# A change to a kernel

A Trainium2 kernel in raw Bass. Each change is traced through the code before it is run; then its result is given, and at the end why.

## The inputs

From the reference program:

~~~python
D_MODEL = 1024
BATCH = 1
SEQ = 512
DEPTH = 2
GRID_W = 64
CTX_LEN = 256
N_EVEN = (DEPTH + 1) // 2
N_ODD = DEPTH // 2
RMS_EPS = 1e-6
POOL_WIDTH = D_MODEL // 2
POOL_WINDOWS = (2, 4, 8, 16)
POOL_GROUP = POOL_WIDTH // len(POOL_WINDOWS)
HG_WIDTH = D_MODEL // 2
HG_HEAD_DIM = 128
HG_HEADS = HG_WIDTH // HG_HEAD_DIM
HG_CHUNK = 64
AB_IN = POOL_WIDTH + 5 * HG_WIDTH
AB_MIX = POOL_WIDTH + HG_WIDTH
ATT_HEAD_DIM = 128
ATT_HEADS = D_MODEL // ATT_HEAD_DIM
ATT_KV_HEADS = 2
ATT_GROUP = ATT_HEADS // ATT_KV_HEADS
ATT_IN = (ATT_HEADS + 2 * ATT_KV_HEADS) * ATT_HEAD_DIM
Q_BLOCK = 128
ROPE_THETA = 10000.0
FFN_HIDDEN = ((8 * D_MODEL + 3 * 256 - 1) // (3 * 256)) * 256
F32 = jnp.float32
N_A_LAYERS = DEPTH // 2
N_B_LAYERS = DEPTH - N_A_LAYERS
GATED_NORM_EPS = 1e-5
SSM_EXPAND = 2
SSM_D_INNER = SSM_EXPAND * D_MODEL
SSM_HEAD_DIM = 64
SSM_N_HEADS = SSM_D_INNER // SSM_HEAD_DIM
SSM_N_GROUPS = 8
SSM_D_STATE = 128
SSM_CONV = 4
SSM_CHUNK = 128
FFN_DIM = 2816
def setup_inputs(seed=0):
    out = dict(first_inputs(seed))
    for name, value in second_inputs(seed + 1).items():
        if name != "x":
            out[name + "_2"] = value
    return out
def setup_inputs(seed=0):
    import zlib
    import numpy as np
    out = dict(_drawn_inputs(seed))
    spreads = {}
    factors = {'norm_g': 2.796,
     'hg_lower': 8.0,
     'hg_onorm_g': 8.0,
     'att_qnorm_g': 8.0,
     'att_knorm_g': 8.0,
     'a_norm_2': 4.427,
     'ssm_conv_b_2': 4.906,
     'ssm_d_2': 200.0,
     'ssm_norm_2': 6.759,
     'kv_norm_2': 8.0,
     'b_norm_2': 8.0,
     'ffn_norm_2': 6.104}
    for name, (base, spread) in spreads.items():
        noise = np.random.default_rng([zlib.crc32(name.encode()), seed]).standard_normal(out[name].shape)
        drawn = base * np.exp(spread * noise) if base else spread * noise
        out[name] = __import__('jax').numpy.asarray(drawn.astype(out[name].dtype))
    for name, factor in factors.items():
        out[name] = (out[name] * factor).astype(out[name].dtype)
    return out
~~~

## The kernel

This version passes the check below. Parts that the changes do not touch are left out, as marked.

~~~python
import numpy as np
import concourse.bass as bass
from concourse import mybir
from contextlib import ExitStack
P = 128
D = 1024
ND = D // P
TL, TC = 512, 256
TA = TL + TC
HID = 2816
NH = HID // P
EPS = 1e-6
GEPS = 1e-5
RAW, SPL = 4, 2
KC = 11
NBANK = 4
# ... lines 17 to 21 left out
NG = 8
NSH = 32
SCALE = float(P) ** -0.5
# ... lines 25 to 27 left out
for _name, _w in (("ada_b", 96), ("norm_g", 64), ("pool_scale", 4), ("hg_lower", 16), ("onorm", 1), ("qn", 1), ("kn", 1),
                  ("a_norm", 8), ("conv_w", 128), ("conv_b", 32), ("ssm_norm", 16), ("d_skip", 16), ("kv_norm", 8),
                  ("b_norm", 8), ("ffn_norm", 16), ("ffn_conv", 264), ("final_norm", 8), ("dt_bias", 1), ("a_log", 1), ("c", 16)):
    VEC[_name] = (_n, _w)
    _n += _w
# ... lines 33 to 39 stand in the diff
NCST = _n
STOP = None
LN_EXP = "natural_log_exp_and_others"
def upto(taken, n, seed=0):
    return taken[0], taken[1] + n + seed
class Counts:
    def __init__(self, make):
        self.make, self.sems, self.at = make, {}, {}
# ... lines 48 to 53 left out
def build(nc, xT, ctxT, cvec, vecs, cst, ada0n, ada0, ada1, w_ab_in, w_ab_out, w_pool, w_f0u, w_f0d, w_att_in, w_att_out,
# ... lines 55 to 58 left out
    with ctx:
# ... lines 60 to 69 left out
        K = 1024
# ... lines 71 to 81 left out
        ones = seq("ones", [P, P])
        ident = seq("ident", [P, P])
# ... lines 84 to 86 left out
        epsv = seq("epsv", [P, 4])
# ... lines 88 to 93 left out
        ps = [two[i // 2][:, 512 * (i % 2):512 * (i % 2) + 512] for i in range(8)]
        def V(name, i=0, n=1):
            a, w = VEC[name]
            return vec[:, a + i:a + i + n]
# ... lines 98 to 100 left out
        def arena(name, shape, off, dt=f32):
            return at(name, shape, A0 + off, dt)
# ... lines 103 to 112 left out
        cnt = Counts(lambda n: ctx.enter_context(nc.semaphore(n)))
# ... lines 114 to 117 left out
        mm_free = cnt.take("mm_free", 0)[0]
        const_in = cnt.take("const_in", 0)[0]
        phase_in = cnt.take("phase_in", 0)[0]
        waited = cnt.take("waited", 0)[0]
        act_step = cnt.take("act_step", 0)[0]
        dve_step = cnt.take("dve_step", 0)[0]
        steps = {"act": 0, "dve": 0}
        def astep(ins):
            steps["act"] += 1
            ins.then_inc(act_step, 1)
            nc.scalar.wait_ge(act_step, steps["act"])
# ... lines 129 to 133 left out
        def sig(eng, ins, taken, n=1):
            sent[taken] = sent.get(taken, 0) + n
            ins.then_inc(taken[0], n)
            eng.wait_ge(*upto(taken, sent[taken]))
# ... lines 138 to 140 left out
            def __init__(self):
                phases.append(self)
            def sp(self, sp): pass
            def pool(self, pool): pass
            def act(self, act): pass
            def dve(self, dve): pass
            def pe(self, pe): pass
        def loaded(n_dmas):
            progress["phase_in"] += n_dmas
            return 16 * progress["phase_in"]
# ... lines 151 to 153 left out
        class Side:
            def sp(self, sp, i, j): pass
            def act_first(self, act): pass
            def dve_first(self, dve): pass
            def act(self, act, i, q): pass
            def dve(self, dve, i, q): pass
            def pe(self, pe, i, n): pass
        class Gemm(Phase):
# ... lines 162 to 187 left out
            def sp(self, sp):
                def turn(i, a):
# ... lines 190 to 197 left out
            def pool(self, pool):
                def turn(i, a):
# ... lines 200 to 215 left out
            def pe(self, pe):
# ... lines 217 to 220 left out
                def first_pair():
                    pe.wait_ge(split_done, RAW + self.chunk0 + SPL)
                    lat = (self.rhs, lambda n: ps[self.bank(n)][:, 0:self.t])
# ... lines 224 to 236 left out
                def turn(i, a):
# ... lines 238 to 299 left out
            def all_read(self):
# ... lines 301 to 403 left out
            def __init__(self, t=TL, acc=None, bufs=None, bank=6, name="sq", between=()):
                self.n, self.bank, self.between = t, bank, between
                self.acc, self.bufs = wk[0] if acc is None else acc, wk[2:4] if bufs is None else bufs
                self.sq_ready, self.sq_added, self.sq_summed = cnt.take(f"{name}_ready", ND), cnt.take(f"{name}_added", ND - 2), cnt.take(f"{name}_summed", 1)
                self.done = upto(self.sq_summed, 1)
# ... lines 409 to 412 left out
            def act(self, act, t, src):
                if t >= 3:
                    act.wait_ge(*upto(self.sq_added, t - 2))
                nc.scalar.activation(self.buf(t), src, ACT.Square, scale=1.0 / 32).then_inc(self.sq_ready[0], 1)
# ... lines 417 to 430 left out
            def __init__(self):
                self.sum = SquareSum()
                self.rstd_ready = cnt.take("rstd_ready", 1)
                self.done = upto(self.rstd_ready, 1)
# ... lines 435 to 438 left out
            def act(self, g, act, t):
                if t == 0:
                    nc.scalar.preload_act_table_set(LN_EXP)
                act.wait_ge(*g.tile_read(t))
                self.sum.act(act, t, x[:, t])
            def pe(self, pe, t):
                self.sum.pe(pe, t)
# ... lines 446 to 479 left out
            def pe(self, pe, t):
                if t < ND - 1:
                    self.sum.pe(pe, t)
# ... lines 483 to 501 left out
            def pe(self, pe, t):
                self.sum.pe(pe, t)
# ... lines 504 to 532 left out
            def __init__(self, gain, next_gain):
                super().__init__(gain)
                self.next_gain = next_gain
                self.hi, self.lo = cnt.take("h_hi_ready", ND), cnt.take("h_lo_ready", ND)
# ... lines 537 to 573 left out
            def __init__(self, gain):
                super().__init__(gain)
                self.csum = SquareSum(TC, csq[2], csq, 7, "csq")
                self.c_rstd = cnt.take("c_rstd", 1)
# ... lines 578 to 588 left out
            def pe(self, pe, t):
                self.sum.pe(pe, t)
                self.csum.pe(pe, t)
# ... lines 592 to 596 left out
            def __init__(self, dst, t, r=None):
                self.dst, self.t, self.sum = dst, t, SquareSum(t)
                self.r = (rstd if r is None else r)[:, 0:t]
                self.rstd_ready = cnt.take("rstd_ready", 1)
                self.done = upto(self.rstd_ready, 1)
# ... lines 602 to 609 left out
            def pe(self, pe, t):
                self.sum.pe(pe, t)
# ... lines 612 to 638 left out
            def pe(self, pe):
                for k in range(self.nt):
                    pe.wait_ge(self.sq_ready[0], self.sq_ready[1] + k + 1)
                    nc.tensor.matmul(ps[6][:, 0:self.t], ones[:], self.bufs[k % 2][:, 0:self.t], start=k == 0,
                                     stop=k == self.nt - 1).then_inc(self.sq_summed[0], 1)
        class Apply(Phase):
# ... lines 645 to 653 left out
            def dve(self, dve):
# ... lines 655 to 657 left out
                for k in range(self.nt + 1):
# ... lines 659 to 661 left out
                    if k >= 1:
# ... lines 663 to 665 left out
                        if self.shift:
                            ins = nc.vector.scalar_tensor_tensor(self.lo(q), src, self.shift(q), hi, ALU.add, ALU.subtract)
# ... lines 668 to 670 left out
            def act(self, act):
                for k in range(self.nt):
                    act.wait_ge(self.scaled[0], self.scaled[1] + k + 1)
                    bias = self.shift(k) if self.shift else 0.0
                    sig(nc.scalar, nc.scalar.activation(self.hi(k), wk[k % 2][:, 0:self.t], ACT.Identity, bias=bias), self.hi_ready)
        class Residual(Phase):
            def __init__(self, xt, yt, nt, t, gain, rms, gate=None):
                super().__init__()
                self.x, self.y, self.nt, self.t, self.gain, self.rms, self.gate = xt, yt, nt, t, gain, rms, gate
                self.scaled, self.added = cnt.take("y_scaled", nt), cnt.take("x_added", nt)
# ... lines 681 to 699 left out
            def __init__(self, name, off):
                self.raw = [arena(f"{name}_raw{i}", [P, D], off + 4 * K * i) for i in range(2)]
                self.c = arena(f"{name}_c", [P, 2, D], off + 8 * K)
                self.junk = [arena(f"{name}_junk{i}", [P, D], off + (16 + 4 * i) * K) for i in range(2)]
        class AdaC(Phase):
            def __init__(self, bufs, gate):
                super().__init__()
                self.bufs, self.gate = bufs, gate
                self.c_in, self.c_ready = cnt.take("c_in", 32), cnt.take("c_ready", 1)
            def sp(self, sp):
                if self.gate:
                    sp.wait_ge(*self.gate)
                for v in range(2):
                    sp.dma_start(self.bufs.c[:, v], cvec[v:v + 1, :].to_broadcast([P, D])).then_inc(self.c_in[0], 16)
            def act(self, act):
                act.wait_ge(*upto(self.c_in, 32))
                sig(nc.scalar, nc.scalar.activation(self.bufs.c[:, :], self.bufs.c[:, :], ACT.Silu), self.c_ready)
# ... lines 717 to 719 left out
            def __init__(self, w, layer, bufs):
                self.w, self.layer, self.bufs, self.m0, self.col = w, layer, bufs, 32 * layer, 16 - 16 * layer
# ... lines 722 to 731 left out
            def __init__(self, rows, first, per, until):
                self.rows, self.first, self.per, self.until = rows, first, per, until
            def sp(self, sp, i, a, j):
                pair = RAW * i + j - 3
                if 0 <= pair < RAW * self.until:
                    for q in range(2):
                        self.rows.load(sp, self.first + 2 * pair + q, q)
# ... lines 739 to 888 left out
            def pe(self, pe, i, n):
                if (i, n) == (7, 1):
                    pe.wait_ge(*upto(self.folded, ND))
                    nc.tensor.matmul(ps[6][:], ones[:], self.acc, start=True, stop=True).then_inc(self.sum[0], 1)
# ... lines 893 to 1027 left out
        LAT, CTX = slice(TC, TA), slice(0, TC)
# ... lines 1029 to 1050 left out
            def __init__(self):
                super().__init__()
                self.val = loaded(2)
                self.diff, self.lb = cnt.take("lb_diff", 1), cnt.take("lb_ready", 1)
# ... lines 1055 to 1063 left out
            def act(self, act):
                act.wait_ge(self.diff[0], self.diff[1] + 1)
                sig(nc.scalar, nc.scalar.activation(lbv, small[:, 24:32], ACT.Sigmoid), self.lb)
        class Windows:
            def __init__(self, edges):
                self.edges = edges
                self.ready = cnt.take("pool_y", 4)
# ... lines 1071 to 1105 left out
        class Hgrn(Phase):
# ... lines 1107 to 1136 left out
            def chunks(self, *use):
                return self.slot(*use)[:, 0:TA].rearrange("p (c t) -> p c t", c=NCH)
# ... lines 1139 to 1154 left out
            def order(self, d):
                return [1, 0, 5, 4, 3, 2] if d else list(range(NCH))
            def sp(self, sp):
                sp.wait_ge(*upto(self.windows.ready, 4))
                sp.dma_start(p_w[:, :, :], w_pool).then_inc(phase_in, 16)
# ... lines 1160 to 1258 left out
            def act(self, act):
# ... lines 1260 to 1277 left out
                for h in range(HEADS + 1):
# ... lines 1279 to 1299 left out
                    if t >= 0:
                        act.wait_ge(*self.ready("sum", t))
                        sig(nc.scalar, nc.scalar.activation(sq, self.slot("sum", t)[:, 0:TA], ACT.Ln, scale=1.0 / P, bias=epsv[:, 0:1]), self.sum_read)
                        nc.scalar.activation(sq, sq, ACT.Exp, scale=-0.5).then_inc(self.rstd[0], 1)
# ... lines 1304 to 1309 left out
            def dve(self, dve):
# ... lines 1311 to 1335 left out
                def mask(h, l):
# ... lines 1337 to 1339 left out
                    nc.vector.copy_predicated(hg_a[h % 2][:, :, :], m, self.chunks("level", h, l)).then_inc(self.masked[0], 1)
                dve.wait_ge(*self.gate)
                queries(0)
                dve.wait_ge(phase_in, self.windows.edges)
# ... lines 1344 to 1393 left out
        def y_evac(dst, cdst=None):
            def act(g, act, i, a):
                for n in range(g.per):
# ... lines 1397 to 1402 left out
                    ins.then_inc(mm_free, 1)
            return act
        class Swiglu:
            def __init__(self, t, hi_buf, lo_buf):
                self.t, self.hi_buf, self.lo_buf = t, hi_buf, lo_buf
                self.silu, self.gated, self.hi = cnt.take("silu_ready", NH), cnt.take("swiglu_gated", NH), cnt.take("hid_hi_ready", NH)
# ... lines 1409 to 1421 left out
            def dve(self, g, dve, i, a):
                for q in range(2):
                    val = g.out(2 * q + 1)
                    dve.wait_ge(chunk_done, g.tile(i, 2 * q + 1))
                    dve.wait_ge(self.silu[0], self.silu[1] + 2 * i + q + 1)
                    nc.vector.tensor_tensor(val, wk[q][:, 0:self.t], val, ALU.mult).then_inc(self.gated[0], 1)
                    dve.wait_ge(self.hi[0], self.hi[1] + 2 * i + q + 1)
# ... lines 1429 to 1502 stand in the diff
                self.gate, self.val = gate, loaded(2)
            def sp(self, sp):
                sp.wait_ge(*self.gate)
                for name, dst in (("cos2", r2_cos), ("sin2", r2_sin)):
                    a, w = CST[name]
                    sp.dma_start(dst[:], cst[0:32, a:a + w]).then_inc(phase_in, 16)
        class RopeEvac:
# ... lines 1510 to 1513 left out
                self.swapped, self.turned, self.roped = cnt.take("rope_swapped", tiles), cnt.take("rope_parts", 2 * tiles), cnt.take("roped", tiles)
            def act(self, g, act, i, a):
                for n in range(4):
                    g.side.act(act, i, n)
                    if 4 * a + n < self.tiles:
                        act.wait_ge(self.roped[0], self.roped[1] + 4 * i + n + 1)
# ... lines 1520 to 1524 left out
                    nc.scalar.copy(dst, src).then_inc(mm_free, 1)
            def dve(self, g, dve, i, a):
                if a == 0:
                    dve.wait_ge(phase_in, self.val)
                    dve.wait_ge(*self.tail.done)
                for n in range(4):
# ... lines 1531 to 1534 left out
                    if 4 * a + n < self.tiles:
                        v, w, t = g.out(n)[0:32], ps[6 + n % 2][0:32, :], wk[2 + n % 2][0:32, :]
                        dve.wait_ge(self.scaled[0], self.scaled[1] + m + 1)
                        nc.vector.stream_shuffle(w, v, SWAP).then_inc(self.swapped[0], 1)
                        dve.wait_ge(self.swapped[0], self.swapped[1] + m + 1)
# ... lines 1540 to 1542 left out
                        nc.vector.tensor_tensor(v, v, t, ALU.add).then_inc(self.roped[0], 1)
        class NextGain(Side):
            def __init__(self, gain):
                self.gain, self.free = gain, cnt.take("h_free", ND - 1)
                self.scaled, self.hi, self.lo = cnt.take("x_scaled", ND), cnt.take("h_hi_ready", ND), cnt.take("h_lo_ready", ND)
# ... lines 1548 to 1560 left out
            def dve(self, dve, i, n):
                if (i, n) != (2, 3):
                    return
                for k in range(ND):
# ... lines 1565 to 1577 stand in the diff
                        pe.wait_ge(*upto(self.copied, i - 1))
                    for j, (src, _) in enumerate(g):
                        last = nc.tensor.transpose(ps[6 + i % 2][:, j * P:(j + 1) * P], src, ident[:])
                    last.then_inc(self.turned[0], 1)
            def act(self, act):
                for i, g in enumerate(self.groups):
                    act.wait_ge(*upto(self.turned, i + 1))
                    for j, (_, dst) in enumerate(g):
                        ins = nc.scalar.copy(dst, ps[6 + i % 2][:, j * P:(j + 1) * P])
                    sig(nc.scalar, ins, self.copied)
# ... lines 1588 to 1596 stand in the diff
                self.pt, self.pt_copied = cnt.take("pt_in_ps", 2 * n), cnt.take("pt_copied", 2 * n)
                self.pv, self.hi, self.lo = cnt.take("pv_in_ps", h), cnt.take("att_hi", h), cnt.take("att_lo", h)
                self.done = upto(self.lo, h)
# ... lines 1600 to 1602 left out
            def pe(self, pe):
# ... lines 1604 to 1610 left out
                def turned(u):
                    pe.wait_ge(*upto(self.p_normed, u + 1))
                    for g in range(2):
                        if u >= 1:
                            pe.wait_ge(*upto(self.pt_copied, 2 * u + g - 1))
                        for c in range(4 * g, 4 if g == 0 else 6):
                            last = nc.tensor.transpose(ps[4 + g][:, c % 4 * P:(c % 4 + 1) * P], s_buf[u % 4][:, c * P:(c + 1) * P], ident[:])
# ... lines 1618 to 1623 stand in the diff
                    for c in ((0, 1), (2,), (3, 4), (5,))[quarter]:
# ... lines 1625 to 1636 stand in the diff
                for u in range(self.n + 7):
                    if 0 <= u - 1 < self.n:
                        m = u - 1
# ... lines 1640 to 1647 left out
                    if u >= 10 and (u - 10) % 4 == 0:
                        h = (u - 10) // 4
                        dve.wait_ge(*upto(self.hi, h + 1))
                        nc.vector.tensor_tensor(self.heads[h]["lo"], ps[6 + h % 2][:], self.heads[h]["hi"].bitcast(f32), ALU.subtract).then_inc(self.lo[0], 1)
            def act(self, act):
                for u in range(self.n + 6):
# ... lines 1654 to 1669 left out
                    if u >= 9 and (u - 9) % 4 == 0:
                        h = (u - 9) // 4
                        act.wait_ge(*upto(self.pv, h + 1))
                        nc.scalar.copy(self.heads[h]["hi"], ps[6 + h % 2][:]).then_inc(self.hi[0], 1)
# ... lines 1674 to 1687 left out
        class Dilated(Phase):
# ... lines 1689 to 1705 left out
            def sp(self, sp):
                sp.wait_ge(*self.early)
                for name, dst in (("band", d_band), ("dilated", d_mask)):
                    a, w = CST[name]
                    sp.dma_start(dst[:], cst[:, a:a + w]).then_inc(phase_in, 16)
# ... lines 1711 to 1809 left out
            def act(self, act):
# ... lines 1811 to 1815 left out
                for u in range(16 + 5):
# ... lines 1817 to 1830 left out
                    if u < 16:
# ... lines 1832 to 1835 left out
                        for n in range(4):
                            ins = nc.scalar.activation(d_p[u % 4][:, 256 * n:256 * n + 256], two[u % 2][:, 256 * n:256 * n + 256], ACT.Exp,
                                                       bias=self.col(u, "neg")[:, n:n + 1], scale=SCALE, accum_out=self.col(u, "sum")[:, n:n + 1])
# ... lines 1839 to 1852 left out
        class SsmConv:
            def __init__(self, tail):
                self.tail, self.scaled = tail, cnt.take("scaled", 48)
                self.first, self.tap, self.out = cnt.take("conv_first", 32), cnt.take("conv_tap", 2 * 32), cnt.take("conv_out", 32)
# ... lines 1857 to 1869 left out
            def dve(self, g, dve, i, a):
                if a == 0:
                    dve.wait_ge(*self.tail.done)
                for n in range(4):
# ... lines 1874 to 1881 left out
                    for e, j in enumerate((2, 1, 0)):
# ... lines 1883 to 1885 left out
                        ins = nc.vector.scalar_tensor_tensor(acc[:, back:TL], g.out(n)[:, 0:TL - back], w, acc[:, back:TL], ALU.mult, ALU.add)
# ... lines 1887 to 1911 left out
        class DtSide(Side):
# ... lines 1913 to 1942 left out
            def act(self, act, i, n):
# ... lines 1944 to 1946 left out
                bias = vec[0:NSH, a:a + 1]
# ... lines 1948 to 1974 left out
            def dve(self, dve, i, n):
# ... lines 1976 to 1978 left out
                bias = vec[0:NSH, a:a + 1]
# ... lines 1980 to 2021 left out
        class Ssd(Phase):
# ... lines 2023 to 2043 left out
            def pe(self, pe):
# ... lines 2045 to 2052 left out
                def head(g):
                    _, b, cc = tiles(g)
# ... lines 2055 to 2107 left out
                for g in range(NG):
                    _, b, cc = tiles(g)
# ... lines 2110 to 2192 left out
            def dve(self, dve):
# ... lines 2194 to 2215 left out
                def tokens(g):
# ... lines 2217 to 2229 left out
                for g in range(NG):
# ... lines 2231 to 2249 left out
                    for k in range(4):
                        for t in range(2):
                            x_, e = zx[:, 16 + 2 * g + t], s_e[t][:]
                            if k:
                                dve.wait_ge(*upto(self.y_step, 8 * g + 2 * (k - 1) + t + 1))
                            if k == 0:
                                dve.wait_ge(*upto(self.e_ready, 2 * g + t + 1))
                                dve.wait_ge(*upto(self.yo, 2 * g + t + 1))
                                ins = nc.vector.tensor_tensor(e, e, ps[6 + t][:], ALU.mult)
                            elif k == 1:
                                dve.wait_ge(*upto(self.yd, 4 * g + 2 * t + 2))
                                ins = nc.vector.tensor_tensor(e, e, ps[4 + t][:], ALU.add)
                            elif k == 2:
                                ins = nc.vector.scalar_tensor_tensor(e, x_, vec[:, a + 2 * g + t:a + 2 * g + t + 1], e, ALU.mult, ALU.add)
                            else:
                                ins = nc.vector.tensor_tensor(x_, e, zx[:, 2 * g + t], ALU.mult)
# ... lines 2266 to 2268 left out
        class ConvFfn:
            def __init__(self, layer, tail):
                self.layer, self.tail, self.scaled = layer, tail, cnt.take("scaled", 2 * NH)
                self.first, self.tap = cnt.take("conv_first", 2 * NH), cnt.take("conv_tap", 4 * NH)
                self.silu, self.gated, self.hi = cnt.take("silu_ready", NH), cnt.take("swiglu_gated", NH), cnt.take("hid_hi_ready", NH)
# ... lines 2274 to 2289 left out
            def dve(self, g, dve, i, a):
                if a == 0:
                    dve.wait_ge(*self.tail.done)
                for q in range(2):
                    m = 2 * i + q
                    for e in range(2):
# ... lines 2296 to 2299 left out
                        for j in (1, 0):
# ... lines 2301 to 2303 left out
                            nc.vector.scalar_tensor_tensor(wk[n][:, back:TL], g.out(n)[:, 0:TL - back], self.col(i, n, j), wk[n][:, back:TL],
                                                           ALU.mult, ALU.add).then_inc(self.tap[0], 1)
# ... lines 2306 to 2310 left out
                    nc.vector.tensor_tensor(self.hid(hid_lo, i, q), gate, self.hid(hid_hi, i, q).bitcast(f32), ALU.subtract).then_inc(mm_free, 2)
        class Load(Phase):
            def __init__(self):
                super().__init__()
            def sp(self, sp):
                sp.dma_start(vec[:], vecs).then_inc(const_in, 16)
                a, w = CST["ident"]
                sp.dma_start(ident[:], cst[:, a:a + w]).then_inc(const_in, 16)
            def dve(self, dve):
# ... lines 2320 to 2322 left out
                for sem_, n in SEEDS:
                    if n and sem_ is not mm_free and sem_ is not chunk_done and sem_ is not split_done:
                        dve.sem_inc(sem_, n)
                dve.wait_ge(const_in, 32)
            def act(self, act):
                act.sem_inc(mm_free, NBANK)
                act.wait_ge(const_in, 32)
                act.wait_ge(dve_step, 1)
            def pool(self, pool):
                pool.sem_inc(split_done, RAW)
            def pe(self, pe):
                pe.sem_inc(chunk_done, SPL)
                pe.wait_ge(dve_step, 1)
                pe.wait_ge(const_in, 32)
        class Store(Phase):
            def __init__(self, rms):
                super().__init__()
                self.rms, self.scaled = rms, cnt.take("out_scaled", ND)
# ... lines 2341 to 2357 left out
        gain = lambda v, q, l=0: lambda k: gains[l][:, v, q, k:k + 1]
# ... lines 2359 to 2371 left out
        gm = Gemm(w_ab_in, 24, 1, 8, hrhs, ctx_rhs=crhs, evac_act=z_evac_act, peel=(1, 2, 3, 4, 5), gate_k=ap.tile_ready, gate_c=apc.tile_ready, rows=turns0,
# ... lines 2373 to 2376 left out
        gm = OutGemm(w_ab_out, 1, 8, lambda k: (mix_hi[k][:, LAT], mix_lo[k][:, LAT]), tail, ctx_rhs=lambda k: (mix_hi[k][:, CTX], mix_lo[k][:, CTX]),
                     k_gate=lambda k: upto(hg.pool_lo, 4) if k < 4 else upto(hg.mix_lo, k - 3), banks=(0, 1, 2), ctx_banks=(3, 4, 5))
        def product(tail, g):
# ... lines 2380 to 2391 left out
        gm = OutGemm(w_f0d, 2, KC, lambda k: (hid_hi[:, k], hid_lo[:, k]), tail, gate=rows1.done,
# ... lines 2393 to 2395 left out
        lat = LatChainSide(gain(0, 3), tail, gain(0, 0, 1), shift(0, 0, 1))
# ... lines 2397 to 2399 left out
        gm = OutGemm(w_f0d, 2, KC, lambda k: (hidc_hi[:, k], hidc_lo[:, k]), tail, gate=guc.all_read, t=TC, hi_act=True)
        z1 = arena("z1", [P, 12, TA], 48 * K)
        v1 = arena("v1", [P, 12, P], 84 * K)
        o1_hi = [arena(f"o1_hi{h}", [P, TL], (48 + 3 * h) * K, f32r) for h in range(8)]
        o1_lo = [arena(f"o1_lo{h}", [P, TL], (90 + 2 * h) * K, f32r) for h in range(8)]
        def z1_evac(g, act, i, a):
            for n in range(4):
                act.wait_ge(chunk_done, g.tile(i, n))
                dst = z1[:, bass.ds(4 * i + n, 1)].rearrange("p o t -> p (o t)")
                ins = nc.scalar.copy(dst[:, 0:TL], g.out(n))
                if a == 2:
                    ins = nc.scalar.copy(dst[:, TL:TA], g.ctx_out(n))
# ... lines 2412 to 2425 stand in the diff
        r = NormAddGainTail(gain(0, 3, 1), vgain("a_norm"))
        gm = ffn_add(w_f1u, w_f1d, ap, Swiglu(TL, hid_hi, hid_lo), r)
        sc = SsmConv(r)
        dt = DtSide(at_.done)
        gm = Gemm(w_ssm, 48, 1, 8, hrhs, evac_act=sc.act, evac_dve=sc.dve, peel=(1, 2, 3, 4), gate_k=r.tile_ready, table=ACT.Silu, side=dt, early=r)
        s = Ssd(gm, sc.out, dt)
        r = AddGainTail(vgain("ffn_norm"))
        gm = product(r, OutGemm(w_ssm_out, 2, 8, lambda k: (ssm_hi[k][:], ssm_lo[k][:]), r, gate=s.y_tile(NG - 1, 1), bank_gate=upto(s.rs, NG),
# ... lines 2434 to 2441 left out
        gm = Gemm(w_kv, 12, 1, 8, hrhs, evac_act=re.act, evac_dve=re.dve, peel=(1, 2), early=r, side=ng, free_k=ng.free[0])
        ng.last_read = (chunk_done, gm.tile(2, 3))
        re = RopeEvac(q2, 24, tuple(range(8, 24)), rt.val, 24, r)
        gm = Gemm(w_q, 24, 1, 8, hrhs, evac_act=re.act, evac_dve=re.dve, peel=(1, 2, 3, 4, 5), early=ng)
        tk = Tokens([(kv[:, 6 + v, c * P:(c + 1) * P], v2[:, v * 4 + c]) for v in range(6) for c in range(4)], gm.all_read)
        at_ = Dilated(tk.done, ng.last_read)
        r = AddGainTail(vgain("ffn_norm", 8))
        gm = product(r, OutGemm(w_o, 1, 8, lambda k: (o2_hi[k][:], o2_lo[k][:]), r, k_gate=lambda k: upto(at_.lo, k + 1), banks=(4, 5, 7, 3)))
# ... lines 2450 to 2454 left out
        def _(sp):
# ... lines 2456 to 2458 left out
        def _(pool):
# ... lines 2460 to 2462 left out
        def _(act):
# ... lines 2464 to 2466 left out
        def _(dve):
            for ph in phases[:STOP]:
                ph.dve(dve)
        @block.tensor
# ... lines 2471 to 2476 stand in the diff
        a, w = CST[name]
        c[:v.shape[0], a:a + w] = v.reshape(v.shape[0], w)
    put("ident", np.eye(P))
    t = np.arange(TL)
# ... lines 2481 to 2499 stand in the diff
    band = np.concatenate([np.where(k_ >= q_, 0, NEG), np.where(k_ <= q_, 0, NEG)], 1)
    put("band", np.stack([np.where(np.arange(2 * P) < P, NEG, band)] + [band] * 3, 1))
    put("dilated", np.concatenate([np.where(k_ <= q_, 0, NEG), np.where(((q_ - k_) % 4 == 0) & (k_ <= q_), 0, NEG)], 1))
    put("ssd_mask", np.where(s_ <= t_, 0, NEG))
    pe = np.zeros((4, 4, 8))
    for g in range(4):
        w = 2 << g
        for a, n in ((0, TC), (1, TL)):
            tt = np.arange(n)
# ... lines 2509 to 2512 left out
def kernel(**inp):
    import concourse.bacc as bacc
    from concourse.bass_utils import run_bass_kernel_spmd as run
    inp = {k: np.asarray(v) for k, v in inp.items()}
    def chunks(w, kt, order=None):
# ... lines 2518 to 2522 left out
    def cols(v):
        return np.ascontiguousarray(v.reshape(-1, P).T)
    def pairs(n):
        return np.arange(2 * n).reshape(2, n).T.reshape(-1)
    vecs = np.zeros((P, NVEC), np.float32)
    def put(name, v):
        a, w = VEC[name]
        vecs[:v.shape[0], a:a + w] = v
    put("ada_b", cols(inp["ada_b"]))
    put("norm_g", cols(inp["norm_g"]))
# ... lines 2533 to 2540 stand in the diff
    put("ssm_norm", cols(inp["ssm_norm_2"]))
    put("d_skip", cols(np.repeat(inp["ssm_d_2"].reshape(-1), 64)))
    put("kv_norm", cols(inp["kv_norm_2"]))
    put("b_norm", cols(inp["b_norm_2"]))
# ... lines 2545 to 2547 left out
    put("final_norm", cols(inp["final_norm_2"]))
    put("dt_bias", inp["ssm_dt_bias_2"].reshape(NSH, 1))
    put("a_log", inp["ssm_a_log_2"].reshape(NSH, 1))
# ... lines 2551 to 2556 stand in the diff
        "ada0n": np.ascontiguousarray(inp["ada_w"][0][:, :2 * D].reshape(ND, P, 2 * D)),
        "ada0": np.ascontiguousarray(inp["ada_w"][0][:, 2 * D:].T.reshape(32, P, D)), "ada1": np.ascontiguousarray(inp["ada_w"][1].T.reshape(48, P, D)),
# ... lines 2559 to 2565 stand in the diff
        "w_o": chunks(inp["att_w_o_2"][0], 8),
        "w_f2u": chunks(inp["ffn_w_up_2"][0], 8, pairs(NH)), "w_f2d": chunks(inp["ffn_w_down_2"][0], KC),
        "w_f3u": chunks(inp["ffn_w_up_2"][1], 8, pairs(NH)), "w_f3d": chunks(inp["ffn_w_down_2"][1], KC),
    }
# ... lines 2570 to 2575 left out
~~~

## The check

Each version is built for the chip and then run in the instruction-level simulator with its race detector on. The run must end, and the outputs must be finite and agree with the reference within bounds. A version can fail by a data race, a semaphore race, a deadlock, NaN or inf, wrong values, a read of memory that it has not written, or a refusal by the build. The simulator fills memory that was never written with NaN and refuses most reads of bytes that still belong to an earlier tile.

## Change 1, to the kernel above

~~~diff
--- before.py
+++ after.py
@@ -33,7 +33,7 @@
 NVEC = _n
 CST = {}
 _n = 0
-for _name, _w in (("ident", 128), ("rot1", 128), ("cos1", TL), ("sin1", TL), ("cos2", TL), ("sin2", TL),
+for _name, _w in (("ident", 128), ("cos1", TL), ("sin1", TL), ("cos2", TL), ("sin2", TL),
                   ("hg_mask", 5 * 128), ("band", 1024), ("dilated", 256), ("pool_edge", 4 * 32), ("ssd_mask", 128)):
     CST[_name] = (_n, _w)
     _n += _w
@@ -1429,74 +1429,80 @@
                     nc.vector.tensor_tensor(self.hid(self.lo_buf, i, q), val, self.hid(self.hi_buf, i, q).bitcast(f32),
                                             ALU.subtract).then_inc(mm_free, 2)
                     g.side.dve(dve, i, q)
-        r_cos = arena("r_cos", [P, TL], 121 * K)
-        r_sin = arena("r_sin", [P, TL], 123 * K)
-        r_rot = arena("r_rot", [P, P], 125 * K)
-        r_sq = [arena(f"r_sq{i}", [P, TA], (32 + 3 * i) * K) for i in range(2)]
-        r_rs = [arena(f"r_rs{i}", [P, TA], (38 + 3 * i) * K) for i in range(2)]
-        r_t = [arena(f"r_t{i}", [P, TL], (44 + 2 * i) * K) for i in range(2)]
+        r_cos = arena("r_cos", [P, TL], 114 * K)
+        r_sin = arena("r_sin", [P, TL], 116 * K)
+        r_swap = [arena("r_swap0", [P, TL], 96 * K), arena("r_swap1", [P, TL], 118 * K)]
+        r_sq = [arena(f"r_sq{i}", [P, TA], (84 + 3 * i) * K) for i in range(2)]
+        r_rs = [arena(f"r_rs{i}", [P, TA if i >= 8 else TL], (90 + 2 * i if i < 3 else 10 + 2 * i if i < 9 else 29) * K) for i in range(10)]
+        SWAP = [(i + 16) % 32 for i in range(32)]
+        class HeadSide(Side):
+            def __init__(self, heads, chain, tables_free):
+                self.heads, self.chain, self.val, self.tables_free = heads, chain, loaded(2), tables_free
+                n = len(heads)
+                self.head_sq, self.head_sum, self.head_rstd = cnt.take("head_sq", n), cnt.take("head_sum", n), cnt.take("head_rstd", n)
+                self.product = None
+                self.last_q = max(m for m, (_, t, _) in enumerate(heads) if t == TL)
+            def sums(self, m):
+                return (ps[7][:], None) if self.heads[m][1] == TL else (ps[4 + m % 2][:], ps[m % 2][:, 0:TC])
+            def sp(self, sp, i, j):
+                if isinstance(i, int) and (i, j) == (1, 0):
+                    sp.wait_ge(*self.tables_free)
+                    for name, dst in (("cos1", r_cos), ("sin1", r_sin)):
+                        a, w = CST[name]
+                        sp.dma_start(dst[:], cst[:, a:a + w]).then_inc(phase_in, 16)
+            def dve_first(self, dve):
+                self.chain.dve_first(dve)
+            def act(self, act, i, n):
+                self.chain.act(act, i, n)
+                t = 4 * i + n
+                if t < len(self.heads):
+                    x_, w, _ = self.heads[t]
+                    act.wait_ge(mm_free, NBANK + self.product.tile0 + t + 1)
+                    if t >= 2:
+                        act.wait_ge(*upto(self.head_sum, t - 1))
+                    nc.scalar.activation(r_sq[t % 2][:, 0:w], x_, ACT.Square).then_inc(self.head_sq[0], 1)
+                m = t - 1
+                if 0 <= m < len(self.heads):
+                    w, r = self.heads[m][1], r_rs[m]
+                    lat, ctx_ = self.sums(m)
+                    act.wait_ge(*upto(self.head_sum, m + 1))
+                    if ctx_ is not None:
+                        astep(nc.scalar.activation(r[:, TL:w], ctx_, ACT.Ln, scale=1.0 / P, bias=epsv[:, 0:1]))
+                    astep(nc.scalar.activation(r[:, 0:TL], lat, ACT.Ln, scale=1.0 / P, bias=epsv[:, 0:1]))
+                    nc.scalar.activation(r[:, 0:w], r[:, 0:w], ACT.Exp, scale=-0.5).then_inc(self.head_rstd[0], 1)
+            def pe(self, pe, i, n):
+                self.chain.pe(pe, i, n)
+                m = 4 * i + n - 1
+                if 0 <= m < len(self.heads):
+                    w = self.heads[m][1]
+                    lat, ctx_ = self.sums(m)
+                    pe.wait_ge(*upto(self.head_sq, m + 1))
+                    if 1 <= m <= self.last_q:
+                        pe.wait_ge(*upto(self.head_rstd, m))
+                    if ctx_ is not None:
+                        nc.tensor.matmul(ctx_, ones[:], r_sq[m % 2][:, TL:w], start=True, stop=True)
+                    nc.tensor.matmul(lat, ones[:], r_sq[m % 2][:, 0:TL], start=True, stop=True).then_inc(self.head_sum[0], 1)
+                if m == self.last_q + 2:
+                    pe.wait_ge(*upto(self.head_rstd, self.last_q + 1))
         class Rope(Phase):
-            def __init__(self, tiles, which, gate, temps):
+            def __init__(self, side):
                 super().__init__()
-                self.tiles, self.which, self.gate, self.val, self.temps = tiles, which, gate, loaded(3), temps
-                n = len(tiles)
-                self.head_sq, self.head_sum, self.head_rstd = cnt.take("head_sq", n), cnt.take("head_sum", n), cnt.take("head_rstd", n)
-                self.head_normed, self.rotated, self.rope_cos = cnt.take("head_normed", n), cnt.take("rotated", n), cnt.take("rope_cos", n)
-                self.rope_sin, self.roped = cnt.take("rope_sin", n), cnt.take("roped", n)
+                self.side, n = side, len(side.heads)
+                self.head_normed, self.swapped = cnt.take("head_normed", n), cnt.take("rope_swapped", n)
+                self.rope_cos, self.rope_sin, self.roped = cnt.take("rope_cos", n), cnt.take("rope_sin", n), cnt.take("roped", n)
                 self.done = upto(self.roped, n)
-            def sp(self, sp):
-                sp.wait_ge(*self.gate)
-                for name, dst in (("cos", r_cos), ("sin", r_sin), ("rot", r_rot)):
-                    a, w = CST[f"{name}{self.which}"]
-                    sp.dma_start(dst[:], cst[:, a:a + w]).then_inc(phase_in, 16)
-            def act(self, act):
-                act.wait_ge(*self.gate)
-                for j, (x_, t, gain) in enumerate(self.tiles):
-                    if gain is not None:
-                        sig(nc.scalar, nc.scalar.activation(r_sq[j % 2][:, 0:t], x_, ACT.Square), self.head_sq)
-                        act.wait_ge(*upto(self.head_sum, j + 1))
-                        if j >= 2:
-                            act.wait_ge(*upto(self.head_normed, j - 1))
-                        r = r_rs[j % 2]
-                        if t > TL:
-                            astep(nc.scalar.activation(r[:, TL:t], ps[2 * (j % 2) + 1][:, 0:t - TL], ACT.Ln, scale=1.0 / P, bias=epsv[:, 0:1]))
-                        astep(nc.scalar.activation(r[:, 0:TL], ps[2 * (j % 2)][:, 0:TL], ACT.Ln, scale=1.0 / P, bias=epsv[:, 0:1]))
-                        sig(nc.scalar, nc.scalar.activation(r[:, 0:t], r[:, 0:t], ACT.Exp, scale=-0.5), self.head_rstd)
-            def pe(self, pe):
-                pe.wait_ge(*self.gate)
-                pe.wait_ge(phase_in, self.val)
-                for j in range(len(self.tiles) + 1):
-                    if j < len(self.tiles) and self.tiles[j][2] is not None:
-                        t = self.tiles[j][1]
-                        pe.wait_ge(*upto(self.head_sq, j + 1))
-                        if t > TL:
-                            nc.tensor.matmul(ps[2 * (j % 2) + 1][:, 0:t - TL], ones[:], r_sq[j % 2][:, TL:t], start=True, stop=True)
-                        nc.tensor.matmul(ps[2 * (j % 2)][:, 0:TL], ones[:], r_sq[j % 2][:, 0:TL], start=True, stop=True).then_inc(self.head_sum[0], 1)
-                    if j >= 1:
-                        m = j - 1
-                        if self.tiles[m][2] is not None:
-                            pe.wait_ge(*upto(self.head_normed, m + 1))
-                        if m >= 2:
-                            pe.wait_ge(*upto(self.rope_sin, m - 1))
-                        nc.tensor.matmul(ps[4 + m % 2][:, 0:TL], r_rot[:], self.tiles[m][0][:, 0:TL], start=True, stop=True).then_inc(self.rotated[0], 1)
             def dve(self, dve):
-                dve.wait_ge(*self.gate)
-                dve.wait_ge(phase_in, self.val)
-                for j in range(len(self.tiles) + 1):
-                    if j < len(self.tiles) and self.tiles[j][2] is not None:
-                        x_, t, gain = self.tiles[j]
-                        dve.wait_ge(*upto(self.head_rstd, j + 1))
-                        sig(nc.vector, nc.vector.scalar_tensor_tensor(x_, x_, gain, r_rs[j % 2][:, 0:t], ALU.mult, ALU.mult), self.head_normed)
-                    if j >= 1:
-                        m = j - 1
-                        x_, tt = self.tiles[m][0], self.temps[m % 2]
-                        dve.wait_ge(*upto(self.rotated, m + 1))
-                        sig(nc.vector, nc.vector.tensor_tensor(tt[:], r_sin[:], ps[4 + m % 2][:, 0:TL], ALU.mult), self.rope_sin)
-                        sig(nc.vector, nc.vector.tensor_tensor(x_[:, 0:TL], x_[:, 0:TL], r_cos[:], ALU.mult), self.rope_cos)
-                        sig(nc.vector, nc.vector.tensor_tensor(x_[:, 0:TL], x_[:, 0:TL], tt[:], ALU.add), self.roped)
+                dve.wait_ge(phase_in, self.side.val)
+                for j, (x_, t, gain) in enumerate(self.side.heads):
+                    w, q = r_swap[j % 2][:], x_[:, 0:TL]
+                    dve.wait_ge(*upto(self.side.head_rstd, j + 1))
+                    sig(nc.vector, nc.vector.scalar_tensor_tensor(x_, x_, gain, r_rs[j][:, 0:t], ALU.mult, ALU.mult), self.head_normed)
+                    sig(nc.vector, nc.vector.stream_shuffle(w, q, SWAP), self.swapped)
+                    sig(nc.vector, nc.vector.tensor_tensor(w, w, r_sin[:], ALU.mult), self.rope_sin)
+                    sig(nc.vector, nc.vector.tensor_tensor(q, q, r_cos[:], ALU.mult), self.rope_cos)
+                    sig(nc.vector, nc.vector.tensor_tensor(q, q, w, ALU.add), self.roped)
         r2_cos = arena("r2_cos", [32, TL], 128 * K)
         r2_sin = arena("r2_sin", [32, TL], 130 * K)
-        SWAP = [(i + 16) % 32 for i in range(32)]
         class RopeTables(Phase):
             def __init__(self, gate):
                 super().__init__()
@@ -1565,13 +1571,17 @@
                     dve.wait_ge(*upto(self.hi, k + 1))
                     nc.vector.tensor_tensor(h_lo[:, k], ps[4 + k % 2][:], h_hi[:, k].bitcast(f32), ALU.subtract).then_inc(self.lo[0], 1)
         class Tokens(Phase):
-            def __init__(self, pairs, gate):
+            def __init__(self, pairs, gate, inside=False):
                 super().__init__()
+                self.inside = inside
                 self.groups = [pairs[i:i + 4] for i in range(0, len(pairs), 4)]
                 self.gate = gate
                 self.turned, self.copied = cnt.take("turned", len(self.groups)), cnt.take("turned_copied", len(self.groups))
                 self.done = upto(self.copied, len(self.groups))
             def pe(self, pe):
+                if not self.inside:
+                    self.turn(pe)
+            def turn(self, pe):
                 pe.wait_ge(*self.gate)
                 for i, g in enumerate(self.groups):
                     if i >= 2:
@@ -1588,9 +1598,10 @@
         s_buf = [arena(f"s_buf{i}", [P, 6 * P], 3 * K * i) for i in range(4)]
         pt_buf = [arena(f"pt_buf{i}", [P, 6, TL], (20 + 12 * i) * K) for i in range(2)]
         class Attention(Phase):
-            def __init__(self, heads, gate):
+            def __init__(self, heads, rope, tokens):
                 super().__init__()
-                self.heads, self.gate, self.n = heads, gate, 4 * len(heads)
+                self.rope, self.tokens = rope, tokens
+                self.heads, self.n = heads, 4 * len(heads)
                 n, h = self.n, len(heads)
                 self.qk, self.row_max, self.neg_max = cnt.take("qk_in_ps", n), cnt.take("row_max", n), cnt.take("neg_max", n)
                 self.p_exp, self.p_inv, self.p_normed = cnt.take("p_exp", n), cnt.take("p_inv", n), cnt.take("p_normed", n)
@@ -1618,6 +1629,8 @@
                         last.then_inc(self.pt[0], 1)
                 def values(h, quarter):
                     if quarter == 0:
+                        if h == 0:
+                            pe.wait_ge(*self.tokens.done)
                         if h >= 2:
                             pe.wait_ge(*upto(self.lo, h - 1))
                         pe.wait_ge(*upto(self.pt_copied, 8 * h + 8))
@@ -1625,12 +1638,16 @@
                         last = nc.tensor.matmul(ps[6 + h % 2][:], self.heads[h]["values"][c], pt_buf[h % 2][:, c], start=c == 0, stop=c == 5)
                     if quarter == 3:
                         last.then_inc(self.pv[0], 1)
-                pe.wait_ge(*self.gate)
+                nq = len(self.heads)
                 for u in range(self.n + 6):
+                    if u % 16 == 0 and u < self.n:
+                        pe.wait_ge(*upto(self.rope.roped, nq + u // 16 + 1))
                     if 0 <= u - 2 < self.n:
                         turned(u - 2)
                     if u < self.n:
                         scores(u)
+                    if u == 0:
+                        self.tokens.turn(pe)
                     if u >= 6:
                         values((u - 6) // 4, (u - 6) % 4)
             def dve(self, dve):
@@ -2412,14 +2429,16 @@
                 ins.then_inc(mm_free, 1)
                 g.side.act(act, i, n)
         cc = CtxChainSide(gain(1, 3), tail, gain(1, 0, 1), shift(1, 0, 1))
+        hs = HeadSide([(z1[:, j, 0:TL], TL, V("qn")) for j in range(8)] + [(z1[:, 8 + j], TA, V("kn")) for j in range(2)], cc, lat.done)
         gm = Gemm(w_att_in, 12, 1, 8, lambda k: (h_hi[:, k], h_lat_lo[:, k]), ctx_rhs=crhs, ctx_from=8, evac_act=z1_evac, peel=(1, 2), gate=lat.done,
-                  side=cc, gate_ctx=cc.done)
-        rp = Rope([(z1[:, j, 0:TL], TL, V("qn")) for j in range(8)] + [(z1[:, 8 + j], TA, V("kn")) for j in range(2)], 1, gm.all_read, r_t)
-        tk = Tokens([(z1[:, 10 + v, c * P:(c + 1) * P], v1[:, v * 6 + c]) for v in range(2) for c in range(6)], rp.done)
+                  side=hs, gate_ctx=cc.done)
+        hs.product = gm
+        rp = Rope(hs)
+        tk = Tokens([(z1[:, 10 + v, c * P:(c + 1) * P], v1[:, v * 6 + c]) for v in range(2) for c in range(6)], gm.all_read, inside=True)
         at_ = at1 = Attention([dict(q=[z1[:, h, n * P:(n + 1) * P] for n in range(4)],
                               keys=[(z1[:, 8 + h // 4, 0:TL], 0, TL), (z1[:, 8 + h // 4, TL:TA], TL, TC)],
                               values=[v1[:, (h // 4) * 6 + c] for c in range(6)],
-                              hi=o1_hi[h][:], lo=o1_lo[h][:]) for h in range(8)], tk.done)
+                              hi=o1_hi[h][:], lo=o1_lo[h][:]) for h in range(8)], rp, tk)
         r = NormAddTail(gain(0, 1, 1))
         gm = OutGemm(w_att_out, 1, 8, lambda k: (o1_hi[k][:], o1_lo[k][:]), r, k_gate=lambda k: upto(at1.lo, k + 1))
         ap = Apply(xt, ND, TL, gain(0, 2, 1), shift(0, 1, 1), hhi, hlo, r)
@@ -2471,6 +2490,9 @@
         def _(pe):
             for ph in phases[:STOP]:
                 ph.pe(pe)
+def head_dims():
+    r = np.arange(32)
+    return np.concatenate([64 * (q // 2) + 16 * (q % 2) + r % 16 + 32 * (r // 16) for q in range(4)])
 def tables():
     c = np.zeros((P, NCST), np.float32)
     def put(name, v):
@@ -2481,19 +2503,14 @@
     inv = 10000.0 ** (-np.arange(32, dtype=np.float32) / np.float32(32))
     pos = [(t // 64).astype(np.float32), (t % 64).astype(np.float32)]
     ang = [p[None, :] * inv.astype(np.float32)[:, None] for p in pos]
-    put("cos1", np.concatenate([np.cos(ang[0])] * 2 + [np.cos(ang[1])] * 2))
-    put("sin1", np.concatenate([np.sin(ang[0])] * 2 + [np.sin(ang[1])] * 2))
+    sign = np.concatenate([-np.ones((32, 1)), np.ones((32, 1))] * 2)
+    order = head_dims()
+    put("cos1", np.concatenate([np.cos(ang[0])] * 2 + [np.cos(ang[1])] * 2)[order])
+    put("sin1", (sign * np.concatenate([np.sin(ang[0])] * 2 + [np.sin(ang[1])] * 2))[order])
     inv2 = np.power(np.float32(500000.0), -np.arange(0, 32, 2, dtype=np.float32) / np.float32(32))
     a2 = t.astype(np.float32)[None, :] * inv2[:, None]
     put("cos2", np.concatenate([np.cos(a2), np.cos(a2), np.ones((96, TL))]))
     put("sin2", np.concatenate([-np.sin(a2), np.sin(a2), np.zeros((96, TL))]))
-    for name, halves in (("rot1", [(0, 32), (64, 32)]),):
-        r = np.zeros((P, P))
-        for a, h in halves:
-            for i in range(h):
-                r[a + h + i, a + i] = -1.0
-                r[a + i, a + h + i] = 1.0
-        put(name, r)
     s_, t_ = np.arange(P)[:, None], np.arange(P)[None, :]
     put("hg_mask", np.stack([(s_ // (2 * half) == t_ // (2 * half)) & (s_ // half != t_ // half) for half in LEVELS[:5]], 1).astype(np.float32))
     q_, k_ = np.arange(P)[:, None], np.arange(P)[None, :]
@@ -2533,8 +2550,8 @@
     put("pool_scale", cols(inp["pool_scale"]))
     put("hg_lower", cols(inp["hg_lower"]))
     put("onorm", cols(inp["hg_onorm_g"]))
-    put("qn", cols(inp["att_qnorm_g"]))
-    put("kn", cols(inp["att_knorm_g"]))
+    put("qn", cols(inp["att_qnorm_g"])[head_dims()])
+    put("kn", cols(inp["att_knorm_g"])[head_dims()])
     put("a_norm", cols(inp["a_norm_2"]))
     put("conv_w", cols(inp["ssm_conv_w_2"]))
     put("conv_b", cols(inp["ssm_conv_b_2"]))
@@ -2551,6 +2568,8 @@
     put("c", np.stack([inp["c"].reshape(ND, P).T, inp["c_ctx"].reshape(ND, P).T], 2).reshape(P, 2 * ND))
     head_order = [0, 1, 2, 3, 20, 21, 22, 23] + [4 + 4 * part + h for h in range(4) for part in range(4)]
     ssm = inp["ssm_w_in_2"][0]
+    heads = np.arange(10)[:, None] * P + head_dims()[None, :]
+    att_in = inp["att_w_in"][0][:, np.concatenate([heads.reshape(-1), np.arange(10 * P, 12 * P)])]
     arrays = {
         "xT": np.ascontiguousarray(inp["x"][0].T), "ctxT": np.ascontiguousarray(inp["ctx"][0].T),
         "cvec": np.stack([inp["c"].reshape(-1), inp["c_ctx"].reshape(-1)]), "vecs": vecs, "cst": tables(),
@@ -2559,7 +2578,7 @@
         "w_ab_in": chunks(inp["ab_w_in"][0], 8, head_order), "w_ab_out": chunks(inp["ab_w_out"][0], 8),
         "w_pool": np.ascontiguousarray(inp["pool_w"][0].transpose(1, 0, 2)),
         "w_f0u": chunks(inp["ffn_w_in"][0], 8, pairs(NH)), "w_f0d": chunks(inp["ffn_w_out"][0], KC),
-        "w_att_in": chunks(inp["att_w_in"][0], 8), "w_att_out": chunks(inp["att_w_out"][0], 8),
+        "w_att_in": chunks(att_in, 8), "w_att_out": chunks(inp["att_w_out"][0], 8),
         "w_f1u": chunks(inp["ffn_w_in"][1], 8, pairs(NH)), "w_f1d": chunks(inp["ffn_w_out"][1], KC),
         "w_ssm": chunks(ssm[:, :6144], 8), "w_dt": np.ascontiguousarray(ssm[:, 6144:].reshape(ND, P, NSH).transpose(1, 0, 2)),
         "w_ssm_out": chunks(inp["ssm_w_out_2"][0], 8), "w_kv": chunks(inp["w_kv_2"], 8), "w_q": chunks(inp["att_w_q_2"][0], 8),
~~~

### Trace

1. The hunks in order.
 - `CST` loses `rot1`, so `NCST` falls by 128.
 - The arena buffers move: `r_cos` 114K, `r_sin` 116K, `r_swap` 96K and 118K, `r_sq` 84K and 87K, and ten `r_rs`.
 - New `HeadSide` runs Square, a ones-matmul, Ln and Exp inside the Gemm, on `ps[7]`, `ps[4+m%2]` and `ps[m%2]`, with `head_sq`, `head_sum` and `head_rstd`.
 - `Rope` becomes DVE only, with `stream_shuffle`.
 - `Tokens` gets `inside` and `turn`.
 - `Attention` drops its gate, waits on `rope.roped`, calls `tokens.turn` after `scores(0)`, and waits for `tokens.done` before `values`.
 - The wiring uses `hs` as the Gemm's side.
 - The host side permutes tables, gains and weights by `head_dims()`.

2. Does the permutation keep the rotation? For quadrant q=0, r=0..15 gives dims 0..15 and r=16..31 gives 32..47. q=1 gives 16..31 and 48..63, and q=2 and q=3 add 64. `SWAP` exchanges r with (r+16)%32, hence d with d+32. The old matrix had `r[a + h + i, a + i] = -1.0`, so output d took -x[d+32] and output d+32 took +x[d]. The new `sign` is -1 on 0..31 and +1 on 32..63, indexed by the same `order`. Q and K columns and both gains get that order, while V columns 1280..1535 stay in place. A dot product of q and k is unchanged by a common permutation. The values agree.

3. Is each new operand legal? The shuffle reads and writes [128, 512] fp32 SBUF within 32-partition groups, at equal start partitions. The DVE products have both inputs in SBUF from partition 0. The ones-matmul writes 512 or 256 fp32 columns, at most one bank. No GpSimd access to PSUM is added.

4. Space overlaps. `r_rs` lies at 90, 92, 94, then 16, 18, 20, 22, 24 (i=3..7), 26..29 (i=8) and 29..32 (i=9). `r_sq` at 84..90 lies on `v1` (12*512 B = 6K). `v1` is written by `Tokens.act` after `turned`, which PE raises after all head sums, and matmuls complete in program order. That closes. `pt_buf[0]` at 20..32 covers `r_rs[5..9]`, but its first write needs `p_normed`, which needs DVE's `row_max` after all of Rope on that queue. Every Rope op ends in a `sig` wait, so that also closes. `o1_lo[0..3]` is written later still by DVE. What else is live at 16..32K, 84..96K and 114..118K during the Gemm is in left-out lines.

5. Do the loads count correctly? `loaded(2)` matches two DMAs at (1, 0), and `Rope.dve` waits `self.side.val`. Whether Gemm calls the side's `sp` with (1, 0), and whether `tile0` exists on Gemm, is left out. Whether `CtxChainSide` has an `act_first` or a per-tile `dve` that is no longer forwarded is also left out.

6. Deadlock inside the Gemm?
 - First trip, t=0: ACT evacuates tile 0, then squares head 0, giving `head_sq` 1.
 - t=1: PE waits `head_sq` 1 and sums head 0 into `ps[7]`. ACT squares head 1, waits `head_sum` 1, and gives `head_rstd` 1.
 - t=5 (m=4): PE waits `head_sq` 5 and `head_rstd` 4, both given by ACT's step 4.
 - t=10 (m=9): PE waits `head_sq` 10, given at ACT's step 9. It writes `ps[1][:, 0:TC]` and `ps[5]`, then waits `head_rstd` 8.
 Each PE wait needs ACT only up to the previous tile, so there is no cycle.

7. Banks inside the Gemm. Heads 0..7 share `ps[7]`. Head m's matmul waits `head_rstd` m, so the previous Ln is finished. The `m == self.last_q + 2` wait protects `ps[7]` from what tile 11 writes there. Head 8 uses `ps[0]` and `ps[4]`, and head 9 uses `ps[1]` and `ps[5]`. Tile 9 was evacuated before its Square, so `head_sq` 10 covers the earlier contents of bank 1.

8. Who reads head 9's sums, and when may PE overwrite them? ACT's step t=10 waits `head_sum` 10, then runs Ln on `ps[1][:, 0:256]`, Ln on `ps[5]`, and Exp, raising `head_rstd` to 10. PE leaves the Gemm having waited only for `head_rstd` 8. The next tile's `mm_free` wait concerns tile 7's bank, which says nothing about ACT's step 10.

9. Now PE enters Attention. At u=0 it executes `pe.wait_ge(*upto(self.rope.roped, nq + u // 16 + 1))` with nq=8, so `roped` 9. That is heads 0..8, and DVE's trip j=8 waited `head_rstd` 9. Head 9's Exp is increment 10. Then `scores(0)` is issued. `self.tokens.turn(pe)`, whose first line waits `gm.all_read`, comes after it.

10. Does `scores(0)` touch bank 1? Its body is left out. The keys are `(…, 0, TL)` and `(…, TL, TC)`, so it produces 512+256 columns. The transposes of `turned` use `ps[4]` and `ps[5]`, and `values` uses `ps[6]` and `ps[7]`. That leaves banks 0..3 for two alternating pairs, as `two[u % 2]` in Dilated. Unit 0 therefore covers bank 0 and bank 1 columns 0..255, or banks 2 and 3 if the pairs were reversed. With the natural pair, the score matmul lands on exactly the bytes that ACT's Ln of head 9 reads.

11. Could another chain order them? DVE's `roped` 9 needs ACT only through step 9. The removed `pe.wait_ge(*self.gate)` was `tk.done`, which followed the whole Rope phase and covered every such read. With banks 2 and 3 instead, tiles 10 and 11 would lack a wait for evacuation, because `all_read` comes later. So either pair meets an unordered ACT read. In time, PE computes tile 11 while ACT does step 10, so the values would usually survive. Nothing printed makes that an order, and the Trainium skill's PSUM page asks for a semaphore guard by bank and quadrant.

12. The rest of Attention. `turned(0)` at u=2 writes `ps[4]` and `ps[5]` after `p_normed`, which follows all of Rope and so `head_rstd` 10. Unit 1 follows `all_read`. At u=16 `roped` 10 guards the second key head. `values(0)` has `tokens.done`. These close.

13. Weighing. Values, shuffle and in-Gemm ordering hold up. The one open place is `scores(0)` against ACT's Ln of head 9 in bank 1: `roped` 9 where only 10 would cover it. A wait inside the left-out `scores` or at the Gemm's end could still close it. The forecast is a data race on PSUM, found before any wrong value shows.

Verdict before the run: it fails with a data race (chance of passing: 40 in 100).

### Result

The version failed with a data race.

~~~text
PsumBankConflict: PSUM bank conflict (core 0): PE WRITE(two0) and the earlier Activation READ(two0) both use PSUM bank 1, partitions 0-31, and nothing orders them: the earlier instruction is Activation instruction #465 and engine PE is only synchronized with Activation instructions through #462.
Prior Instruction I-4102 : ACT Activation wait:S[head_sum]>=10 out=[dt.float32@r_rs9_185_set+512:[[768, 128], [1, 256]]] in=[dt.float32@two0_set+512:[[1024, 128], [1, 256]], dt.float32@epsv_66_set:[[4, 128], [1, 1]], 0.0078125, 0] func=ActivationFunctionType.Ln  update:S[act_step]++1
Current Instruction I-16487 :  PE Matmult out=[dt.float32@two0_set+512:[[1024, 128], [1, 256]]] in=[dt.float32@z1_300_set+6656:[[9216, 128], [1, 256]], dt.float32@z1_300_set:[[9216, 128], [1, 128]]] start_tensor_calc=True stop_tensor_calc=True tile_size=(128, 128) tile_position=(0, 0)  update:S[qk_in_ps]++1
~~~

## Trying a fix

Steps 8 to 10 found this. `qk_in_ps` marks the PE write as `scores(0)`, into `two0`, bank 1. Activation #465 is head 9's context Ln, waiting `head_sum` 10 and writing `r_rs9`; PE is ordered only through #462. `roped` 9 omits `head_rstd` 10, which the repair supplies before the first score.

~~~diff
--- before.py
+++ after.py
@@ -1640,4 +1640,5 @@
                         last.then_inc(self.pv[0], 1)
                 nq = len(self.heads)
+                pe.wait_ge(*upto(self.rope.side.head_rstd, len(self.rope.side.heads)))
                 for u in range(self.n + 6):
                     if u % 16 == 0 and u < self.n:
~~~

Head 9's Exp raises `head_rstd` to 10 after both Ln reads have been waited for, so the first score is ordered after them. ACT reaches that increment without anything from Attention, so no cycle arises, and no counter is added. `all_read` still precedes unit 1. The risk is a later conflict that this stop hid, in arena bytes or bank uses that rest on left-out lines. Chance of passing: 82 in 100.

The patched version passed the check.

The pass confirms that the wait for `head_rstd` 10 closes the conflict and exposes no further fault in the check; the patched version was not run on a chip. It cures the fault. It gives up only the overlap of the first scores with ACT's work on head 9, and the rest of `Rope` stays free. The same wait could stand in `HeadSide.pe` at the last side call, provided that the left-out `Gemm.pe` makes that call after it has issued tile 10, which ACT needs for its step 10; that placement was not run. The remark on unit 1 rests on the left-out `scores`.

## Why change 1 failed

The rule is to guard PSUM by bank and quadrant, as the Trainium skill's PSUM page asks. Before the change `tk.done`, gated by `rp.done`, stood before the first score.

On a chip (not run), an overlap raises `PSUM_COLLISION`, and an early write would replace the sum. PE's work on tile 11 makes that a matter of timing, but no wait excludes it.

The trace in hindsight. The forecast was right. Steps 8 to 11 decided it, and they hold.

Step 10 inferred the score banks from a left-out body; the message confirms the natural pair. Step 7's remark on tile 11 and `ps[7]`, and step 11's case of banks 2 and 3, also rest on left-out lines, and the result does not test the latter.

The open doubts of step 5 (the side's `sp` call, `tile0`, forwarding of `act_first`) and of step 4 (what else lives in the arena) produced no fault in the patched version, which passed with those lines unchanged.

To carry over. When a phase-wide gate is replaced by a per-item semaphore count, list every PSUM bank the earlier work may still be using. Check that the new count, or some other wait, puts the last such access before the new work's first write to that bank, for later matmuls as well as the first. Here 9 of 10 heads were covered and the tenth read bank 1.
